# A change to a kernel

A Trainium2 kernel in Tile. Each change is traced through the code before it is run; then its result is given, and at the end why.

## The inputs

From the reference program:

~~~python
D_MODEL = 2048
BATCH = 1
SEQ = 256
DEPTH = 2
N_MIXERS = 4
EPS = 1e-6
CHUNK = 64
RET_HEADS = 8
RET_DK = D_MODEL // RET_HEADS
RET_DV = 2 * RET_DK
RET_IN = 2 * RET_HEADS * RET_DK + 2 * RET_HEADS * RET_DV
ROPE_BASE = 10000.0
CONV_WIDTH = 3
GLA_HEADS = 4
GLA_DK = D_MODEL // 2 // GLA_HEADS
GLA_DV = D_MODEL // GLA_HEADS
GLA_GATE_RANK = 16
GLA_GATE_TAU = 16.0
GLA_IN = 2 * GLA_HEADS * GLA_DK + 2 * GLA_HEADS * GLA_DV + GLA_GATE_RANK
POOL_WINDOWS = (2, 4, 8, 16)
POOL_GROUPS = len(POOL_WINDOWS)
POOL_GROUP = D_MODEL // POOL_GROUPS
D_FF = -(-8 * D_MODEL // (3 * 256)) * 256
N_RET = (DEPTH + 3) // N_MIXERS
N_CONV = (DEPTH + 2) // N_MIXERS
N_GLA = (DEPTH + 1) // N_MIXERS
N_POOL = DEPTH // N_MIXERS
kernel_name = "interleaved_hybrid_ret_conv_gla_pool_adaln"
_drawn_inputs = setup_inputs
def setup_inputs(seed: int = 0) -> dict:
    key = jax.random.key(seed)
    ks = jax.random.split(key, 20)
    D = D_MODEL
    return {
        "x": _normal(ks[0], (BATCH, SEQ, D), 1.0),
        "c": _normal(ks[1], (BATCH, D), 1.0),
        "positions": jnp.broadcast_to(jnp.arange(SEQ, dtype=jnp.int32), (BATCH, SEQ)),
        "w_mod": _normal(ks[2], (DEPTH, D, 6 * D), 0.5 * D ** -0.5),
        "b_mod": _normal(ks[3], (DEPTH, 6 * D), 0.02),
        "norm1_g": 1.0 + _normal(ks[4], (DEPTH, D), 0.02),
        "norm2_g": 1.0 + _normal(ks[5], (DEPTH, D), 0.02),
        "ret_w_in": _normal(ks[6], (N_RET, D, RET_IN), D ** -0.5),
        "ret_w_out": _normal(ks[7], (N_RET, RET_HEADS * RET_DV, D), (RET_HEADS * RET_DV) ** -0.5),
        "conv_w_in": _normal(ks[8], (N_CONV, D, 3 * D), D ** -0.5),
        "conv_w": _normal(ks[9], (N_CONV, CONV_WIDTH, D), CONV_WIDTH ** -0.5),
        "conv_w_out": _normal(ks[10], (N_CONV, D, D), D ** -0.5),
        "gla_w_in": _normal(ks[11], (N_GLA, D, GLA_IN), D ** -0.5),
        "gla_w_gate_up": _normal(ks[12], (N_GLA, GLA_GATE_RANK, GLA_HEADS * GLA_DK), GLA_GATE_RANK ** -0.5),
        "gla_b_gate": _normal(ks[13], (N_GLA, GLA_HEADS * GLA_DK), 0.02),
        "gla_w_out": _normal(ks[14], (N_GLA, GLA_HEADS * GLA_DV, D), (GLA_HEADS * GLA_DV) ** -0.5),
        "pool_w": _normal(ks[15], (N_POOL, POOL_GROUPS, POOL_GROUP, POOL_GROUP), POOL_GROUP ** -0.5),
        "pool_scale": 1.0 + _normal(ks[16], (N_POOL, D), 0.1),
        "ffn_w_in": _normal(ks[17], (DEPTH, D, 2 * D_FF), D ** -0.5),
        "ffn_w_out": _normal(ks[18], (DEPTH, D_FF, D), D_FF ** -0.5),
        "final_g": 1.0 + _normal(ks[19], (D,), 0.02),
    }
def setup_inputs(seed=0):
    import zlib
    import numpy as np
    out = dict(_drawn_inputs(seed))
    spreads = {}
    factors = {'norm1_g': 3.43, 'norm2_g': 6.381, 'final_g': 2.92}
    for name, (base, spread) in spreads.items():
        noise = np.random.default_rng([zlib.crc32(name.encode()), seed]).standard_normal(out[name].shape)
        drawn = base * np.exp(spread * noise) if base else spread * noise
        out[name] = __import__('jax').numpy.asarray(drawn.astype(out[name].dtype))
    for name, factor in factors.items():
        out[name] = (out[name] * factor).astype(out[name].dtype)
    return out
~~~

## The kernel

This version passes the check below. Parts that the changes do not touch are left out, as marked.

~~~python
import math
from contextlib import ExitStack
import numpy as np
import concourse.bass as bass
import concourse.tile as tile
from concourse import mybir
from concourse._compat import with_exitstack
F32 = mybir.dt.float32
F32R = mybir.dt.float32r
I32 = mybir.dt.int32
AF = mybir.ActivationFunctionType
ALU = mybir.AluOpType
PSUM = bass.MemoryType.PSUM
P = 128
D = 2048
S = 256
KT = D // P
DEPTH = 2
EPS = 1e-6
HEADS = 8
DK = 256
DV = 512
DFF = 5632
FT = DFF // P
CONV_W = 3
# ... lines 26 to 34 stand in the diff
TAIL_ROWS = 6
IN_SEVEN, OUT_SEVEN, TURNS_AT, BESIDE_CB, BESIDE_SUMS = (3, 4, 6), ((2, 4, 6), (2, 4, 6)), 2, 40, 48
LAST_TILES = 20, 24
STORE_AT, LOAD_AT = 0, 2
LEAD_RET, LEAD_CONV, LEAD_FFN = 6, 4, 2
AHEAD = 2
MOD_LEAD = 64
MOST = 0.045
MOD_PRIO = -300
# ... lines 44 to 49 stand in the diff
class Group:
    def __init__(self, cols, width=P, ks=range(KT)):
        self.items = [c if isinstance(c, tuple) else (c, width) for c in cols]
        self.cols, self.ks = [c for c, _ in self.items], list(ks)
        self.n = sum(w for _, w in self.items) // P
    def blocks(self):
        return [(k, c, w) for k in self.ks for c, w in self.items]
    def uses(self):
        return [(self, k, c, w) for k in self.ks for c, w in self.items]
def ret_in_groups():
    qkg, v = [], []
    for h in range(HEADS):
        q = [Q0 + h * DK + i * P for i in range(2)]
        k = [K0 + h * DK + i * P for i in range(2)]
        qkg.append([q, k, [(G0 + h * DV, DV)]])
        v.append(Group([V0 + h * DV], DV))
    done = [0] * HEADS
    spans = []
    for heads, (a, b) in SPANS:
        assert all(done[h] == a for h in heads)
        for h in heads:
            done[h] = b
        spans.append(Group([c for h in heads for part in qkg[h] for c in part], ks=range(a, b)))
    rest = [[Group(c, ks=range(done[h], KT)) for c in qkg[h]] for h in range(HEADS)]
    return spans, list(zip(rest, v))
def led(cols):
    return [Group(cols[:LEAD])] + [Group([c]) for c in cols[LEAD:]]
def out_groups(parts, tail, lead):
    cols = [c * P for c in range(KT)]
    out = []
    for ks in parts:
        led = cols[:lead]
        out.append([Group(led, ks=ks[:-tail])] + [Group([c], ks=ks[-tail:]) for c in led])
        out[-1] += [Group([c], ks=ks) for c in cols[lead:]]
# ... lines 84 to 87 left out
def head_rows():
    n = DV // P
    ks = [n * h + i for h in HEAD_ORDER for i in range(n)]
    return [ks[: len(ks) // 2], ks[len(ks) // 2 :]]
def conv_in_groups():
    return led([part * D + j * P for j in range(KT) for part in range(3)])
def ffn_in_groups():
    n = FT // 2
    cols = [[part * DFF + j * P for j in range(s * n, (s + 1) * n) for part in range(2)] for s in range(2)]
    return [led(cols[0]), [Group([c]) for c in cols[1]]]
RET_SPANS, RET_HEADS = ret_in_groups()
FIRST_KS = SPANS[0][1][1]
RET_OUT = out_groups(head_rows(), DV // P, LEAD_RET)
CONV_IN = conv_in_groups()
CONV_OUT = out_groups([range(KT)], 1, LEAD_CONV)[0]
FFN_IN = ffn_in_groups()
FFN_OUT = out_groups(halves(DFF), 2, LEAD_FFN)
# ... lines 105 to 107 left out
        self.cols, self.ks = cols, list(ks)
# ... lines 109 to 115 left out
def last_in():
    n, rows = LAST_TILES[0], [(i, [2 * i, 2 * i + 1]) for i in range(KT // 2)]
    cols = [part * DFF + j * P for j in range(n - 4, n) for part in range(2)]
# ... lines 119 to 121 left out
def last_out(part):
    first, n = part * LAST_TILES[0], LAST_TILES[part]
    order = list(range(n // 2))
    if not part:
        a, b = order[-2:]
        order = order[:5] + [a, order[6], b, order[5], order[7]]
    rows = [(i, [first + 2 * i, first + 2 * i + 1]) for i in order]
    out = []
    for c in range(0, D, 2 * DV):
        cols, rest = [c, c + DV], 0
# ... lines 132 to 155 left out
        for part in range(2):
# ... lines 157 to 166 left out
    at = 0
    for key, i, g in in_use_order():
# ... lines 169 to 183 left out
    return np.ascontiguousarray(np.concatenate(parts, axis=1).astype(np.float32))
@with_exitstack
def trunk(ctx: ExitStack, tc: tile.TileContext, x_in, c_in, pos_in, w_mod, cols_in, gain_in, tab_in, w_all, out):
    nc = tc.nc
    const = ctx.enter_context(tc.tile_pool(name="const", bufs=1))
# ... lines 189 to 192 left out
    def name(s):
        serial[0] += 1
        return f"{s}_{serial[0]}"
    def tmp(tag, shape=(P, S), dtype=F32, pool=work, bufs=None):
        return pool.tile(list(shape), dtype, tag=tag, name=name(tag), bufs=bufs)
    ctx.enter_context(tc.manual_schedule(engines={mybir.EngineType.PE}))
    ones = const.tile([P, P], F32, tag="ones", name="ones")
    nc.vector.memset(ones, 1.0)
    cb = const.tile([P, D], F32, tag="cb", name="cb")
    const.tile([P, BESIDE_CB], F32, tag="beside_cb", name="beside_cb")
    x4 = [const.tile([P, 4, S], F32, tag=f"x{i}", name=f"x{i}") for i in range(0, KT, 4)]
    x = [t[:, j, :] for t in x4 for j in range(4)]
    n_cols = cols_in.shape[1]
    cols = const.tile([P, n_cols], F32, tag="cols", name="cols")
    at = [0]
# ... lines 208 to 214 left out
    tab = const.tile([P, 1 + P], F32, tag="tab", name="tab")
    inv_freq, ident = tab[:, 0:1], tab[:, 1 : 1 + P]
    half = const.tile([P, 2], F32, tag="half", name="half")
# ... lines 218 to 220 left out
    mod_a = [[const.tile([P, KT], F32, tag=f"a{l}{i}", name=f"a{l}{i}") for i in range(2)] for l in range(DEPTH)]
    mod_s = [[const.tile([P, KT], F32, tag=f"s{l}{i}", name=f"s{l}{i}") for i in range(2)] for l in range(DEPTH)]
    mod_g = [[const.tile([P, KT], F32, tag=f"g{l}{i}", name=f"g{l}{i}") for i in range(2)] for l in range(DEPTH)]
    def mod_raw(t, pool=wpool, bufs=RAW_BUFS):
        raw = pool.tile([P, CHUNK], F32, tag="raw", name=name("raw"), bufs=bufs)
        nc.sync.dma_start(raw, w_mod[t])
        return raw
    def modulation(layer, which, j):
        t = layer * 6 * KT + which * KT + j
        raw = mod_raw(t)
        total = tmp("msum", (P, 1), bufs=4)
        with tc.high_priority(offset=MOD_PRIO):
            nc.vector.scalar_tensor_tensor(raw, raw, 1.0, cb, op0=ALU.mult, op1=ALU.mult, accum_out=total)
        b = b_mod[:, t : t + 1]
        norm = 0 if which < SH2 else 1
        if which in (SC1, SC2):
            m = tmp("mcol", (P, 1), bufs=4)
            nc.gpsimd.tensor_scalar(m, total, b, 1.0, op0=ALU.add, op1=ALU.add)
            dst = mod_a[layer][norm][:, j : j + 1]
            nc.gpsimd.tensor_tensor(dst, m, gain[norm][layer][:, j : j + 1], op=ALU.mult)
        else:
            dst = (mod_s if which in (SH1, SH2) else mod_g)[layer][norm][:, j : j + 1]
            nc.gpsimd.tensor_tensor(dst, total, b, op=ALU.add)
    todo = []
    for layer in range(DEPTH):
        order = [GT1, SC2, SH2, GT2] if layer == 0 else [SC1, SH1, GT1, SC2, SH2, GT2]
        todo += [(layer, which, j) for which in order for j in range(KT)]
    n_mod = len(todo)
    todo.reverse()
    first = RET_SPANS[0].n * FIRST_KS
    early = sum(g.n * len(g.ks) for g in RET_SPANS)
    plan_mod = [(early, 0), (1024, 18), (1984, 49), (5184, n_mod)]
    units, allowed = [0], [0.0]
    def paced(n):
        units[0] += n
        due = 0
        for (a, i), (b, j) in zip(plan_mod, plan_mod[1:]):
            if units[0] >= a:
                due = min(j, i + (units[0] - a) * (j - i) // (b - a))
        allowed[0] = min(allowed[0] + n * MOST, 2.0) if n <= 64 else 0.0
        while todo and n_mod - len(todo) < due and allowed[0] >= 1.0:
            allowed[0] -= 1.0
            modulation(*todo.pop())
    def needed(layer, which, last=KT - 1):
        while any(m[:2] == (layer, which) and m[2] <= last for m in todo):
            modulation(*todo.pop())
# ... lines 267 to 293 stand in the diff
        b = [whole[:, i : i + DV] for i in range(0, CHUNK, DV)]
        raw = whole[:, :HALF] if piece in (0, 4) else whole[:, HALF:]
        if piece == 2:
            nc.vector.tensor_tensor(differences, whole[:, DV : 3 * DV], whole[:, : 2 * DV], op=ALU.subtract)
        elif piece == 3:
            raw = differences
        elif piece == 4:
            nc.vector.tensor_tensor(b[1], b[2], differences[:, :DV], op=ALU.subtract)
        elif piece == 5:
            nc.vector.tensor_tensor(b[3], b[3], b[1], op=ALU.subtract)
            raw = b[3]
        width, at = raw.shape[1], HALF * (taken_places[0] % PLACES)
        taken_places[0] += 1
        hi, lo = [t[:, at : at + width] for t in split_weights]
        nc.scalar.copy(hi, raw)
        if between:
            between()
        nc.vector.tensor_tensor(lo, raw, hi.bitcast(F32), op=ALU.subtract)
        ready.append((hi, lo, width))
    taken_places = [0]
    split_weights = [
        wpool.tile([P, PLACES * HALF], F32R, tag=tag, name=tag) for tag in ("hi", "lo")
    ]
    prepared = [0]
    def fits():
        return prepared[0] < len(pieces) and len(ready) + 1 <= PLACES
    def take(group, k, col, width=P):
        assert order.pop() == (group, k, col, width)
        i = place[0] or 0
        if i == 0:
            if place[0] == 0:
                ready.pop(0)
            while len(ready) < 1 + AHEAD * (units[0] >= first) or units[0] >= early and fits():
                n = len(ready)
                prepare()
                if len(ready) == n:
                    break
        place[0] = (i + width) % ready[0][2]
        return [t[:, i : i + width] for t in ready[0][:2]]
    def bank():
        return ps.tile([P, 2, S], F32, tag="bank", name=name("bank"))
    asides, since = [], [0]
    def ticked(n):
        since[0] += n
        if asides and since[0] >= asides[0][0]:
            asides.pop(0)[1]()
            since[0] = 0
    def product(g, act, base=0, before=None, banks=None, last=True):
        fresh = not banks
        banks = banks or [bank() for _ in g.cols]
        for k in g.ks:
            if before:
                before(k)
            h = act[k - base]
            for c, pt in zip(g.cols, banks):
                hi, lo = take(g, k, c)
                nc.tensor.matmul(
                    pt, hi, h, start=fresh and k == g.ks[0], stop=False, skip_group_check=True
                )
                nc.tensor.matmul(
                    pt[:, 1, :], lo, h[:, 0, :], start=False, stop=last and k == g.ks[-1], skip_group_check=True
                )
            ticked(len(g.cols))
        paced(len(g.cols) * len(g.ks))
        return banks
    def thrice(o, x, w, first, last):
        (hi, lo), (w_hi, w_lo) = x, w
        nc.tensor.matmul(o, hi, w_hi, start=first, stop=False)
        nc.tensor.matmul(o, hi, w_lo, start=False, stop=False)
        nc.tensor.matmul(o, lo, w_hi, start=False, stop=last)
    def half_of(h, t):
        return [h[:, i, t * P : (t + 1) * P] for i in range(2)]
# ... lines 366 to 381 stand in the diff
                    by_token(both, hi, lo, h, k == g.ks[0], k == g.ks[-1])
                    at += 4
                    continue
                pt = banks[at // 2][:, at % 2, :]
                first, last = k == g.ks[0] and at % 2 == 0, k == g.ks[-1]
                nc.tensor.matmul(pt, hi, h[:, 0, :], start=first, stop=False, skip_group_check=True)
                nc.tensor.matmul(pt, hi, h[:, 1, :], start=False, stop=False, skip_group_check=True)
                nc.tensor.matmul(pt, lo, h[:, 0, :], start=False, stop=last, skip_group_check=True)
                at += 1
            ticked(g.n)
        paced(g.n * len(g.ks))
        return banks
    def summed(pt, dst=None, at=slice(0, S)):
        low = tmp("low", bufs=2)
        nc.scalar.copy(low[:, at], pt[:, 1, at])
        dst = tmp("sum", bufs=4) if dst is None else dst
        nc.vector.tensor_tensor(dst, pt[:, 0, at], low[:, at], op=ALU.add)
        return dst
    def split(dst, src, at=slice(None)):
        nc.scalar.copy(dst[:, 0, at], src)
        nc.vector.tensor_tensor(dst[:, 1, at], src, dst[:, 0, at].bitcast(F32), op=ALU.subtract)
    def squares(acc, t, tag="acc"):
        if acc is None:
            acc = tmp(tag, bufs=1)
            nc.scalar.activation(acc, t, AF.Square)
        else:
            sq = tmp("sq", bufs=2)
            nc.scalar.activation(sq, t, AF.Square)
            nc.vector.tensor_tensor(acc, acc, sq, op=ALU.add)
        return acc
    def norm_sums(accs, between=None):
        pt = bank()
        for i, acc in enumerate(accs):
            if i and between:
                between()
            for t in range(2):
                nc.tensor.matmul(
                    pt[:, 0, t : t + 1], acc[:, t * P : (t + 1) * P], ones[:, 0:1],
                    start=i == 0 and t == 0, stop=i == len(accs) - 1, skip_group_check=True,
                )
        return pt
    def norm_roots(pt, n):
        return roots_of(pt[:, 0, 0:2], n)
    def roots_of(total, n):
        r = tmp("rs", (P, 2), bufs=4)
        nc.vector.tensor_scalar(r, total, 1.0 / n, EPS, op0=ALU.mult, op1=ALU.add)
        r2 = tmp("rs", (P, 2), bufs=4)
        nc.gpsimd.tensor_tensor(r2, r, half, op=ALU.pow)
        return r2
    def norm_spread(r):
        pb = bank()
        for t in range(2):
            nc.tensor.matmul(
                pb[:, 0, t * P : (t + 1) * P], r[:, t : t + 1].to_broadcast([P, P]), ident, start=True, stop=True
            )
        return pb[:, 0, :]
# ... lines 438 to 463 left out
    def scaled_only(layer, norm, j):
        needed(layer, SC2 if norm else SC1, j)
        a = mod_a[layer][norm][:, j : j + 1]
        high, low = raw_all[:, j, ENDS : ENDS + S], raw_all[:, j, ENDS + S :]
        nc.scalar.activation(high, x[j], AF.Identity, scale=a)
        nc.vector.scalar_tensor_tensor(low, x[j], a, high.bitcast(F32), op0=ALU.mult, op1=ALU.subtract)
    def normed(accs, layer, norm, g):
# ... lines 471 to 475 left out
        banks = [bank().rearrange("p a b -> p (a b)")[:, : S + 2] for _ in g.cols]
        made = [0]
        def more(n):
            while made[0] < n:
                modulated(h[made[0]], made[0], root, layer, norm)
                made[0] += 1
        for k in g.ks:
            high, low = raw_all[:, k, : ENDS + S], raw_all[:, k, ENDS + S :]
# ... lines 484 to 497 left out
        def total(pt, dst=None):
# ... lines 499 to 508 left out
    def output(groups, act, which, last, after=None, base=None):
        layer, gate = which[0], mod_g[which[0]][which[1] == GT2]
        first, *groups = groups
        base, acc = first.ks[0] if base is None else base, None
        banks = product(first, act, base, last=False)
        for j, g in enumerate(groups):
            needed(*which, j)
            col = gate[:, j : j + 1]
            if last and j == KT - 1:
                (pt,) = packed(g, act, base)
                nc.vector.scalar_tensor_tensor(x[j], pt[:, 0, :], col, x[j], op0=ALU.mult, op1=ALU.add)
                acc = [acc, squares(None, x[j], "acc1")]
# ... lines 521 to 527 left out
            if last:
                acc = squares(acc, x[j])
            if after:
                after(j)
    with ExitStack() as inner:
        rm = inner.enter_context(tc.tile_pool(name="rmid", bufs=1))
        def angles():
            both = rm.tile([P, 2, S], I32, tag="mid17", name=name("angles"))
# ... lines 536 to 551 left out
            def turns(turn):
                nc.vector.tensor_scalar(k, ang, 1.0 / two_pi, turn, op0=ALU.mult, op1=ALU.add)
                nc.vector.tensor_scalar(k, k, magic, None, op0=ALU.add)
                nc.vector.tensor_scalar(k, k, -magic, None, op0=ALU.add)
            def rest_of(dst, shift):
                r = ang
                for part in parts:
                    nc.vector.scalar_tensor_tensor(dst, k, -part, r, op0=ALU.mult, op1=ALU.add)
                    r = dst
                if shift:
                    nc.vector.tensor_scalar(r, r, shift, None, op0=ALU.add)
# ... lines 563 to 570 left out
        sin = rm.tile([P, S], F32, tag="sin", name="sin")
        cos = rm.tile([P, S], F32, tag="cos", name="cos")
        ahead = {}
        free, tag_of = [f"mid{n}" for n in range(20)], {}
        def rm_tile(key, dtype=F32):
            tag_of[key] = free.pop(0)
            return rm.tile([P, 2, S], dtype, tag=tag_of[key], name=name("rm"))
        def held(key, pt):
            if key in ahead:
                nc.vector.tensor_tensor(ahead[key], ahead[key], pt, op=ALU.add)
            else:
                ahead[key] = rm_tile(key)
                nc.scalar.copy(ahead[key], pt)
        with tc.tile_pool(name="start", bufs=1) as sp:
            raws_of, totals = {}, {}
            def loaded(which, k):
                if k < KT:
                    raws_of[which, k] = mod_raw(which * KT + k, sp, START_RAWS)
            def reduced(which, k):
                if k < KT:
                    raw = raws_of.pop((which, k))
                    total = totals[which, k] = tmp("msum", (P, 1), bufs=4)
                    nc.vector.scalar_tensor_tensor(raw, raw, 1.0, cb, op0=ALU.mult, op1=ALU.mult, accum_out=total)
            def column(which, k):
                dst = (mod_a if which == SC1 else mod_s)[0][0][:, k : k + 1]
                if which == SC1:
                    scale, bias = gain[0][0][:, k : k + 1], gain_1[:, k : k + 1]
                else:
                    scale, bias = 1.0, b_mod[:, which * KT + k : which * KT + k + 1]
# ... lines 600 to 618 stand in the diff
            def both_reduced(k):
                reduced(SC1, k + 1)
                after_scale(k)
                ahead_of(k + 2)
            def after_scale(k):
                reduced(SH1, k + 1)
                if k % 2 == 0 and k + 2 < KT:
                    norm_two(k // 2 + 1)
            def ahead_of(k):
                loaded(SC1, k)
                loaded(SH1, k)
# ... lines 630 to 701 stand in the diff
                at += steps
            for i, turn in enumerate(angles()):
                due.append((at + (i + 1) * 0.5, turn))
            def more(n):
# ... lines 706 to 719 stand in the diff
                        else:
                            due.append((step[0] + 0.2 * (i - 4), lambda key=key, pt=pt: held(key, pt)))
                    due.sort(key=lambda d: d[0])
                for i, pt in enumerate(span(RET_SPANS[-1])):
                    ahead[4, i] = pt
                while due:
                    due.pop(0)[1]()
        mid = [None] * (4 * HEADS)
        rp = inner.enter_context(tc.tile_pool(name="rpool", bufs=1))
        def rope(s, tag, ours):
            a = tmp("qa", (P, 2, S), pool=rp, bufs=1)
            nc.vector.tensor_tensor(a, s, cos.unsqueeze(1).to_broadcast([P, 2, S]), op=ALU.mult)
            b = s if ours else tmp("qs", (P, 2, S), pool=rp, bufs=1)
            nc.vector.tensor_tensor(b, s, sin.unsqueeze(1).to_broadcast([P, 2, S]), op=ALU.mult)
            nc.vector.tensor_tensor(a[:, 0, :], a[:, 0, :], b[:, 1, :], op=ALU.subtract)
            nc.vector.tensor_tensor(a[:, 1, :], a[:, 1, :], b[:, 0, :], op=ALU.add)
            dst = rp.tile([P, 2, 2, S], F32R, tag=tag, name=name(tag))
            nc.scalar.copy(dst[:, 0, :, :], a)
            nc.vector.tensor_tensor(dst[:, 1, :, :], a, dst[:, 0, :, :].bitcast(F32), op=ALU.subtract)
            return dst
        def gate(s):
# ... lines 741 to 743 left out
        def values(head, g):
            pts = packed(g, h)
            v = rp.tile([P, 2, 2, DV], F32R, tag="v", name=name("v"))
            for t, pt in enumerate(pts):
                o = pt.rearrange("p a b -> p (a b)")
                nc.scalar.copy(v[:, t, 0, :], o)
                nc.vector.tensor_tensor(v[:, t, 1, :], o, v[:, t, 0, :].bitcast(F32), op=ALU.subtract)
            return v
        def scores(head, q, k):
            decay = rp.tile([P, S], F32, tag="decay", name=name("decay"), bufs=1)
            nc.sync.dma_start(decay, tab_in[:, 1 + P + head * S : 1 + P + (head + 1) * S])
            both = []
            for jt in range(2):
                at = slice(jt * P, S)
                n = S - jt * P
                pt = bank()
                for d in range(2):
                    kd = k[:, :, d, jt * P : (jt + 1) * P]
                    nc.tensor.matmul(
                        pt[:, :, at], kd[:, 0, :], q[:, :, d, at], start=d == 0, stop=False, skip_group_check=True
# ... lines 764 to 770 left out
                sp = rp.tile([P, 2, n], F32R, tag=f"sp{jt}", name=name("sp"))
# ... lines 772 to 774 left out
        def mixed(head, both, v, sg):
            total = tmp("osum", (P, 2), bufs=2)
            pts, os = [], []
            def outputs(t):
# ... lines 779 to 781 left out
                for jt in range(t + 1):
                    sp = both[jt][:, :, (t - jt) * P : (t - jt + 1) * P]
# ... lines 784 to 786 left out
                sq = rp.tile([P, DV], F32, tag="o", name=name("sq"), bufs=2)
# ... lines 788 to 806 left out
                    mid[n] = rm_tile(("mid", n), F32R)
                    split(mid[n], turned[i // 2][:, i % 2, :])
            return list(zip(STEPS, [lambda: outputs(0), last_outputs, ends]))
        def pair(head, i):
# ... lines 811 to 813 left out
            sums = packed(g, h)
            for j, pt in enumerate(sums):
                key = (head, i + j)
# ... lines 817 to 823 left out
        def projections(head):
# ... lines 825 to 827 left out
            sp = scores(head, q, k)
# ... lines 829 to 831 left out
        def ret_out(part, last):
            after = (lambda j: scaled_only(0, 1, j)) if last else None
            acc = output(RET_OUT[part], mid, (0, GT1), last, after, base=0)
# ... lines 835 to 843 left out
        acc = ret_out(1, True)
        h = rows_at(0)
    mixing = ctx.enter_context(ExitStack())
    mpool = mixing.enter_context(tc.tile_pool(name="mpool", bufs=1))
    def sums(g):
        (pt,) = product(g, h)
# ... lines 850 to 855 left out
    for part, groups in enumerate(FFN_IN):
        mid = [mpool.tile([P, 2, S], F32R, tag=f"mid{i}", name=name("mid")) for i in range(FT // 2)]
# ... lines 858 to 866 left out
        acc = output(FFN_OUT[part], mid, (0, GT2), part == 1, (lambda j: scaled_only(1, 0, j)) if part else None)
    mid = [mpool.tile([P, 2, S], F32R, tag=f"mid{i}", name=name("mid")) for i in range(KT)]
# ... lines 869 to 888 left out
    acc = output(CONV_OUT, mid, (1, GT1), True, lambda j: scaled_only(1, 1, j))
    mixing.close()
    mpool = ctx.enter_context(tc.tile_pool(name="last", bufs=1))
# ... lines 892 to 895 left out
        return [mpool.tile([P, 2, 2, S], F32R, tag=f"mid{i}", name=name("mid")) for i in range(n // 2)]
# ... lines 897 to 901 left out
        pt = bank().rearrange("p a b -> p (a b)")
# ... lines 903 to 906 left out
    in_cb = const.tile([P, D], F32R, tag="cb", name="in_cb")
# ... lines 908 to 925 left out
    def made_in_sums():
# ... lines 927 to 929 left out
        for i in IN_SEVEN:
            both = tmp("u512", (P, 2, S), pool=mpool, bufs=3)
            for n in range(2):
                k = 2 * i + n
                high, low = [h[k].bitcast(F32)[:, v, :] for v in range(2)]
# ... lines 935 to 943 left out
    def gate_stored():
        needed(1, GT2)
        pt = bank()
        nc.tensor.transpose(pt[:KT, 0, :P], mod_g[1][1], ident)
        row = tmp("row", (KT, P), pool=mpool, bufs=1)
# ... lines 949 to 956 left out
    sums_of = mpool.tile([P, 2], F32, tag="sums", name="sums")
# ... lines 958 to 964 left out
    def added(t, c, pt, last):
        u, xs = tmp("u512", (P, DV), pool=mpool, bufs=3), at(xt[t], c)
        nc.vector.tensor_tensor(u, pt, gate_of[c], op=ALU.mult)
        nc.vector.tensor_tensor(xs, xs, u, op=ALU.add)
        if not last:
            return
        nc.scalar.activation(u, xs, AF.Square, accum_out=total[:, t, c : c + 1])
        if c < 3:
            nc.vector.tensor_tensor(xs, xs, gain_of[c], op=ALU.mult)
        if c == 2:
            some = sums_of[:, t : t + 1]
            nc.gpsimd.tensor_tensor(some, total[:, t, 0:1], total[:, t, 1:2], op=ALU.add)
            nc.gpsimd.tensor_tensor(some, some, total[:, t, 2:3], op=ALU.add)
            nc.gpsimd.tensor_scalar(some, some, 1.0 / D, EPS, op0=ALU.mult, op1=ALU.add)
# ... lines 979 to 1016 left out
    def gathered(groups, act, base, sums, beside=None, mixed=None):
        ours = {(t, j): flat_bank() for t in range(2) for j in range(2)}
        banks, n = [], len(sums)
        for i, g in enumerate(groups):
            if beside:
                beside(i)
            if i == TURNS_AT and waiting:
                waiting.pop(0)()
            if isinstance(g, Seven):
                n -= 1
                banks = banks or [flat_bank() for _ in range(4)]
# ... lines 1028 to 1058 left out
    def last_input(groups, pairs, seven):
        ours, extra = gathered(groups, h, 0, in_sums)
        for (t, j), pt in ours.items():
# ... lines 1062 to 1068 left out
        def turned():
            for n, (dst, of) in enumerate(zip(pairs, seven)):
# ... lines 1071 to 1075 left out
                if of is not None:
                    both = tmp("u512", (P, 2, S), pool=mpool, bufs=3)
# ... lines 1078 to 1082 left out
        waiting.append(turned)
    def last_output(part, c, groups, act, base):
# ... lines 1085 to 1097 left out
        sums = {i: three(v) for i, v in zip(OUT_SEVEN[part], tokens_sums)}
        ours, extra = gathered(groups, act, base, sums, beside, mixed if final else None)
        if final:
            return
        for (t, j), pt in ours.items():
            nc.vector.tensor_tensor(extra[t, j], pt, extra[t, j], op=ALU.add)
        for (t, j), v in extra.items():
            gated(t, c + j, v, MOD_PRIO)
            if part:
                xs, n = at(xt[t], c + j), c + j
                nc.scalar.activation(v, xs, AF.Square, accum_out=total[:, t, n : n + 1])
                nc.vector.tensor_tensor(xs, xs, gain_of[n], op=ALU.mult)
    def first_rows(pairs):
        pending, done = [], 0
        for i, g in enumerate(LAST_FIRSTS):
            pending += [sums(g)] if i else normed(acc, 1, 1, g)
            while len(pending) >= 2:
                both = tmp("u512", (P, 2, S), pool=mpool, bufs=3)
                g1, m = both[:, 0, :], both[:, 1, :]
                silu_times(*pending[:2], g1, m)
                pending = pending[2:]
                split(pairs[done // 2][:, done % 2], m)
                done += 1
            for turn_of in turns[4 * (i - 1) : 4 * i] if i else ():
                turn_of()
    for part in range(2):
        n = LAST_TILES[part] // 2
        mid = mids(LAST_TILES[part]) if part else first_mid
        if not part:
            first_rows(mid[-2:])
            made_in_sums()
        for i, groups in enumerate(LAST_IN[part]):
            due = OUT_SEVEN[part]
            seven = [tokens_sums[due.index(q)] if q in due else None for q in (2 * i, 2 * i + 1)]
            last_input(groups, mid[2 * i : 2 * i + 2], seven)
        act = [mid[k // 2][:, k % 2] for k in range(2 * n)]
        for c, groups in enumerate(LAST_OUT[part]):
            last_output(part, 2 * c, groups, act, part * LAST_TILES[0])
    assert not todo
def kernel(**inputs):
    import concourse.bacc as bacc
    from concourse.bass_utils import run_bass_kernel_spmd
# ... lines 1140 to 1146 stand in the diff
            np.concatenate(
                [columns(a[k]) for k in ("b_mod", "norm1_g", "norm2_g", "conv_w")], axis=1
            )
        ),
        "gain_in": np.ascontiguousarray(a["final_g"].reshape(1, D)),
        "tab_in": table(),
    }
    arrays["w_all"] = laid_out(a)
    nc = bacc.Bacc("TRN2", target_bir_lowering=False, num_devices=1, dynamic_dma_scratch_size=512)
    aps = {
        k: nc.dram_tensor(k, v.shape, mybir.dt.from_np(v.dtype), kind="ExternalInput").ap() for k, v in arrays.items()
    }
    out = nc.dram_tensor("out", (2, P, D), F32, kind="ExternalOutput").ap()
    with tile.TileContext(nc) as tc:
        trunk(
            tc,
            *[aps[k] for k in ("x_in", "c_in", "pos_in", "w_mod", "cols_in", "gain_in", "tab_in", "w_all")],
            out,
        )
    r = run_bass_kernel_spmd(nc, [arrays], core_ids=[0])
    got = r.results[0]["out"]
    return np.ascontiguousarray(got.reshape(S, D))[None]
~~~

## The check

Each version is built for the chip and then run in the instruction-level simulator with its race detector on. The run must end, and the outputs must be finite and agree with the reference within bounds. A version can fail by a data race, a semaphore race, a deadlock, NaN or inf, wrong values, a read of memory that it has not written, or a refusal by the build. The simulator fills memory that was never written with NaN and refuses most reads of bytes that still belong to an earlier tile. Tile gives a tile its slot at its first write; tiles of one tag take their slots in the order in which the code first writes them, while other ready work may be reordered; a deadlock over slots is found when the kernel is built. The race detector takes semaphore waits and drains, with what follows from them, as order. Queue order serves between TensorE's matmuls and transposes, except in the row-tile case below; on another engine it does not order a compute instruction's write after an earlier compute instruction's read, whatever the distance. It also counts as data races, when nothing orders them, two engines on one PSUM bank and 32-partition quadrant, reads included; two matmuls from different row tiles of one tiling mode into one bank and quadrant; and two Pool instructions in which different Q7 cores both read or both write the same 16 partitions, the cores being counted from each operand's start partition. A wait on an engine's compute instruction covers its earlier compute instructions. Most reads of SBUF or PSUM bytes last written under another tensor's name are refused, padding included.

## Change 1, to the kernel above

~~~diff
--- before.py
+++ after.py
@@ -26,9 +26,9 @@
 ROPE_BASE = 10000.0
 CHUNK = 2048
 HALF = 1024
-SPANS = (((0, 1), (0, 2)), ((2, 3), (0, 6)), ((0, 1), (2, 10)), ((2, 3), (6, 12)), ((4,), (0, 16)))
+SPANS = (((0, 1), (0, 2)), ((2, 3), (0, 5)), ((0, 1), (2, 10)), ((2, 3), (5, 13)), ((4,), (0, 16)))
 HEAD_ORDER = (4, 0, 2, 1, 5, 3, 6, 7)
-ROW_STEPS = (1.4, 2.0)
+ROW_STEPS, ROWS_AT, PREPARED = (1.4, 1.8, 2.2), (4, 6), 1.0
 START_RAWS = 4
 LEAD = 6
 ROOTS_AT, SPREAD_AT = 1, 3
@@ -44,6 +44,7 @@
 STEPS = (8, 8, 20)
 RAW_BUFS = 4
 PLACES = 5
+FETCHED, PLAIN, WARM, ADDED = 2, 3, (5, 6), ()
 LEFT, ENDS, EARLIER = 8, 2, 120
 Q0, K0, V0, G0 = 0, HEADS * DK, 2 * HEADS * DK, 2 * HEADS * DK + HEADS * DV
 SH1, SC1, GT1, SH2, SC2, GT2 = range(6)
@@ -267,27 +268,32 @@
     groups = [g for _, _, g in in_use_order()]
     order = [use for g in groups for use in g.uses()]
     order.reverse()
-    ready, place, raws, fetched, n_fetched = [], [None], [], [], [0]
+    ready, place, raws, fetched, n_fetched = [], [None], [], {}, [0]
     in_seven, n = set(), 0
     for g in groups:
         if isinstance(g, Seven):
             in_seven.add(n // CHUNK)
         n += g.n * P * len(g.ks)
-    pieces = [(i, p) for i in range(w_all.shape[0]) for p in ((2, 3, 4, 5) if i in in_seven else (0, 1))]
+    pieces = [(i, p) for i in range(PLAIN, w_all.shape[0]) for p in ((2, 3, 4, 5) if i in in_seven else (0, 1))]
     def fetch():
         raw = wpool.tile([P, CHUNK], F32, tag="raw", name=name("raw"), bufs=RAW_BUFS)
         nc.sync.dma_start(raw, w_all[n_fetched[0]])
+        fetched[n_fetched[0]] = raw
         n_fetched[0] += 1
-        fetched.append(raw)
+    fulls, used = {}, [0]
+    def next_raw(i=None):
+        i = used[0] if i is None else i
+        used[0] += i < PLAIN
+        while n_fetched[0] <= i + (FETCHED if i < PLAIN else 0):
+            fetch()
+        return fetched.pop(i)
     def prepare(between=None):
         if prepared[0] == len(pieces):
             return
-        _, piece = pieces[prepared[0]]
+        index, piece = pieces[prepared[0]]
         prepared[0] += 1
         if piece in (0, 2):
-            if not fetched:
-                fetch()
-            raws[:] = [fetched.pop(0)]
+            raws[:] = [next_raw(index)]
             while first <= units[0] < early and len(fetched) < RAW_BUFS - 1 and n_fetched[0] < w_all.shape[0]:
                 fetch()
         whole = raws[0]
@@ -366,16 +372,31 @@
     def by_token(banks, hi, lo, h, first, last, halves=range(2)):
         for t in halves:
             thrice(banks[t], half_of(h, t), (hi, lo), first, last)
-    def packed(g, act, base=0, before=None, between=None, banks=None):
+    def packed(g, act, base=0, before=None, between=None, banks=None, plain=()):
         banks = banks or [bank() for _ in range((g.n + 1) // 2)]
         for k in g.ks:
             if before:
                 before(k)
             h = act[k - base]
-            at = 0
+            at, raw, o = 0, next_raw() if k in plain else None, 0
             for i, (c, width) in enumerate(g.items):
                 if between and i == len(g.items) // 2:
                     between(k)
+                if raw is not None:
+                    assert order.pop() == (g, k, c, width)
+                    w, o = raw[:, o : o + width], o + width
+                    first, last = k == g.ks[0] and at % 2 == 0, k == g.ks[-1]
+                    if width == DV:
+                        for t in range(2):
+                            both = banks[at // 2 + t].rearrange("p a b -> p (a b)")
+                            nc.tensor.matmul(both, fulls[k][:, t * P : (t + 1) * P], w, start=first, stop=last)
+                        at += 4
+                        continue
+                    nc.tensor.matmul(
+                        banks[at // 2][:, at % 2, :], w, fulls[k], start=first, stop=last, skip_group_check=True
+                    )
+                    at += 1
+                    continue
                 hi, lo = take(g, k, c, width)
                 if width == DV:
                     both = [v.rearrange("p a b -> p (a b)") for v in banks[at // 2 : at // 2 + 2]]
@@ -600,19 +621,19 @@
                 nc.scalar.activation(dst, totals.pop((which, k)), AF.Identity, bias=bias, scale=scale)
                 return dst
             normed_x = {}
-            def norm_two(i):
+            def norm_two(i, n=2):
                 t = normed_x[i] = rm.tile([P, 2, S], F32, tag=f"mid{18 + i % 2}", name=name("two"))
-                both = x4[i // 2][:, 2 * (i % 2) : 2 * (i % 2) + 2, :]
-                nc.vector.tensor_tensor(t, both, rb.unsqueeze(1).to_broadcast([P, 2, S]), op=ALU.mult)
+                for j in range(0, 2, n):
+                    both = x4[i // 2][:, 2 * (i % 2) + j : 2 * (i % 2) + j + n, :]
+                    nc.vector.tensor_tensor(
+                        t[:, j : j + n, :], both, rb.unsqueeze(1).to_broadcast([P, n, S]), op=ALU.mult
+                    )
             def row(k):
                 a, b = (column(SC1, k), column(SH1, k)) if k else first_cols
                 t = normed_x[k // 2][:, k % 2, :]
-                full = tmp("u", bufs=3)
-                if k:
-                    nc.scalar.activation(full, t, AF.Identity, bias=b, scale=a)
-                else:
-                    nc.vector.tensor_scalar(full, t, a, b, op0=ALU.mult, op1=ALU.add)
-                nc.scalar.activation(h[k][:, 0, :], t, AF.Identity, bias=b, scale=a)
+                full = fulls[k] = tmp("u", bufs=3)
+                nc.scalar.activation(full, t, AF.Identity, bias=b, scale=a)
+                nc.scalar.copy(h[k][:, 0, :], full)
                 return lambda: nc.vector.tensor_tensor(
                     h[k][:, 1, :], full, h[k][:, 0, :].bitcast(F32), op=ALU.subtract
                 )
@@ -630,72 +651,97 @@
                 if k < FIRST_KS + 2:
                     fetch()
             with tc.manual_schedule(engines={mybir.EngineType.DVE, mybir.EngineType.Activation}):
-                c_row = sp.tile([1, D], F32, tag="raw", name=name("raw"), bufs=START_RAWS)
-                nc.sync.dma_start(c_row, c_in)
+                nc.sync.dma_start(cb[0:4, : 2 * S + 4], c_in)
+                loaded(SC1, 0)
                 for i in range(4):
                     nc.sync.dma_start(x4[i], x_in[:, 4 * i : 4 * i + 4, :])
-                loaded(SC1, 0)
-                nc.sync.dma_start(cols, cols_in)
+                    if i == 0:
+                        nc.sync.dma_start(cols, cols_in)
                 loaded(SH1, 0)
+                fetch()
                 nc.sync.dma_start(tab, tab_in[:, : 1 + P])
-                fetch()
                 nc.scalar.activation(half, half, AF.Silu)
                 nc.vector.memset(half, -0.5)
-                eps = const.tile([P, 1], F32, tag="eps", name="eps")
-                nc.vector.memset(eps, EPS)
+                part = rm.tile([P, P], F32, tag="mid17", name="part")
+                nc.vector.memset(part, 1.0 / D)
                 ahead_of(1)
-                spread_c = []
-                for i in range(0, D, 2 * S):
-                    pt = bank().rearrange("p a b -> p (a b)")
-                    nc.tensor.matmul(pt, ones[0:1, :], c_row[:, i : i + 2 * S], start=True, stop=True)
-                    spread_c.append(pt)
+                idle = bank()
+                def kept_warm(n):
+                    for _ in range(n):
+                        nc.tensor.matmul(idle[:, 0, :P], ones, ones, start=True, stop=True)
+                kept_warm(WARM[0])
+                c_parts = [rm.tile([P, 2 * S], F32R, tag=f"mid{12 + i}", name=f"c_parts{i}") for i in range(2)]
+                chosen = rm.tile([P, 4, P], F32R, tag="mid15", name="chosen")
+                c_rows, unit = cb[0:4, : 2 * S], cb[0:4, 2 * S : 2 * S + 4]
+                nc.vector.tensor_copy(chosen[0:4, :, :], unit.unsqueeze(2).to_broadcast([4, 4, P]))
+                nc.scalar.copy(c_parts[0][0:4, :], c_rows)
+                nc.vector.tensor_tensor(
+                    c_parts[1][0:4, :], c_rows, c_parts[0][0:4, :].bitcast(F32), op=ALU.subtract
+                )
+                spread_c = [bank().rearrange("p a b -> p (a b)") for _ in range(4)]
+                for i, pt in enumerate(spread_c):
+                    for n in range(2):
+                        nc.tensor.matmul(pt, chosen[0:4, i, :], c_parts[n][0:4, :], start=n == 0, stop=n == 1)
+                kept_warm(WARM[1])
+                mean = bank()[:, 0, :]
+                sq = [rm.tile([P, 2, S], F32, tag=f"mid{n}", name=name("sq")) for n in range(8)]
+                half_x = [x4[n // 2][:, 2 * (n % 2) : 2 * (n % 2) + 2, :] for n in range(8)]
+                def square(n, on_dve=False):
+                    if on_dve:
+                        nc.vector.tensor_tensor(sq[n], half_x[n], half_x[n], op=ALU.mult)
+                    else:
+                        nc.scalar.activation(sq[n], half_x[n], AF.Square)
+                def summed_squares(n):
+                    for j in range(2):
+                        nc.tensor.matmul(
+                            mean, part, sq[n][:, j, :],
+                            start=n == 0 and j == 0, stop=n == 7 and j == 1, skip_group_check=True,
+                        )
                 def silu(i):
                     nc.scalar.activation(cb[:, 2 * S * i : 2 * S * i + 2 * S], spread_c[i], AF.Silu)
-                def square(i):
-                    sq = [rm.tile([P, 2, S], F32, tag=f"mid{2 * i + n}", name=name("sq")) for n in range(2)]
-                    for n in range(2):
-                        nc.scalar.activation(sq[n], x4[i][:, 2 * n : 2 * n + 2, :], AF.Square)
-                    return sq
-                def added(a, b):
-                    for n in range(2):
-                        nc.vector.tensor_tensor(a[n], a[n], b[n], op=ALU.add)
-                acc = square(0)
-                for i in range(1, 4):
-                    added(acc, square(i))
+                gain_1 = const.tile([P, KT], F32, tag="gain1", name="gain1")
                 for i in range(4):
                     silu(i)
-                nc.vector.tensor_tensor(acc[0], acc[0], acc[1], op=ALU.add)
-                nc.vector.tensor_tensor(acc[0][:, 0, :], acc[0][:, 0, :], acc[0][:, 1, :], op=ALU.add)
-                pt = norm_sums([acc[0][:, 0, :]])
+                square(0, True)
+                square(1, True)
                 reduced(SC1, 0)
-                gain_1 = const.tile([P, KT], F32, tag="gain1", name="gain1")
                 nc.vector.scalar_tensor_tensor(
                     gain_1, b_mod[:, SC1 * KT : (SC1 + 1) * KT], 1.0, gain[0][0], op0=ALU.add, op1=ALU.mult
                 )
+                for n in range(2, 8):
+                    square(n)
+                first_cols = [column(SC1, 0)]
+                for n in (4, 6):
+                    nc.vector.tensor_tensor(sq[n + 1], sq[n], sq[n + 1], op=ALU.add)
+                for n in (0, 1, 2, 3, 5, 7):
+                    summed_squares(n)
                 reduced(SH1, 0)
-                mean = tmp("rs", (P, 2), bufs=4)
-                nc.scalar.activation(mean, pt[:, 0, 0:2], AF.Identity, bias=eps, scale=1.0 / D)
-                first_cols = [column(SC1, 0)]
-                r = tmp("rs", (P, 2), bufs=4)
-                nc.gpsimd.tensor_tensor(r, mean, half, op=ALU.pow)
                 rb = tmp("rb", bufs=1)
-                nc.scalar.copy(rb, norm_spread(r))
-                norm_two(0)
+                nc.vector.tensor_scalar(rb, mean, EPS, None, op0=ALU.add)
+                nc.scalar.activation(rb, rb, AF.Sqrt)
+                nc.vector.reciprocal(rb, rb)
                 first_cols.append(column(SH1, 0))
+                norm_two(0, 1)
+                lows = {0: row(0)}
                 banks = [bank() for _ in range(8)]
                 def before(k):
-                    low = []
-                    prepare(lambda: low.append(row(k)))
-                    low[0]()
-                pts = packed(RET_SPANS[0], h, before=before, between=both_reduced, banks=banks)
-                prepare()
-                prepare()
+                    if k:
+                        lows[k] = row(k)
+                def between(k):
+                    lows[k]()
+                    both_reduced(k)
+                    if k == FIRST_KS - 1 and PLAIN == FIRST_KS:
+                        prepare()
+                        prepare()
+                pts = packed(RET_SPANS[0], h, before=before, between=between, banks=banks, plain=range(FIRST_KS))
                 for i, pt in enumerate(pts):
                     held(divmod(i, 4), pt)
             due, step = [], [0.0]
-            at = 0.0
+            at, plain_rows = 0.0, range(PLAIN - FIRST_KS)
+            if plain_rows:
+                due += [(len(plain_rows) - PREPARED + 0.5 * i, prepare) for i in range(2)]
             for k in range(FIRST_KS, KT):
-                steps = ROW_STEPS[k >= SPANS[1][1][1]]
+                steps = ROW_STEPS[(k >= ROWS_AT[0]) + (k >= ROWS_AT[1])]
                 due.append((at, lambda k=k: (row(k)(), ahead_of(k + 2))))
                 due.append((at + steps / 3, lambda k=k: reduced(SC1, k + 1)))
                 due.append((at + steps * 2 / 3, lambda k=k: after_scale(k)))
@@ -706,14 +752,16 @@
                 while due and step[0] >= due[0][0]:
                     due.pop(0)[1]()
                 step[0] += n / (2.0 * HEADS)
-            def span(g):
+            due.sort(key=lambda d: d[0])
+            def span(g, plain=()):
                 n = g.n // 2
                 return packed(
-                    g, h, before=lambda k: more(n), between=lambda k: more(n), banks=[bank() for _ in range(n)]
+                    g, h, before=lambda k: more(n), between=lambda k: more(n), banks=[bank() for _ in range(n)],
+                    plain=plain,
                 )
             with tc.manual_schedule(engines={mybir.EngineType.DVE, mybir.EngineType.Activation}):
                 for (heads, _), g in zip(SPANS[1:-1], RET_SPANS[1:-1]):
-                    for i, pt in enumerate(span(g)):
+                    for i, pt in enumerate(span(g, plain_rows if g is RET_SPANS[1] else ())):
                         key = (heads[i // 4], i % 4)
                         if key not in ahead or i < 4:
                             held(key, pt)
@@ -1140,7 +1188,7 @@
     a = {k: np.asarray(v) for k, v in inputs.items()}
     arrays = {
         "x_in": np.ascontiguousarray(a["x"][0].T.reshape(KT, P, S).transpose(1, 0, 2)),
-        "c_in": np.ascontiguousarray(a["c"]),
+        "c_in": np.concatenate([a["c"].reshape(4, D // 4), np.eye(4, dtype=np.float32)], 1),
         "pos_in": np.ascontiguousarray(a["positions"]),
         "w_mod": np.ascontiguousarray(a["w_mod"].transpose(0, 2, 1)).reshape(DEPTH * 6 * KT, P, D),
         "cols_in": np.ascontiguousarray(
~~~

### Trace

1. Hunks in order.
   - Constants: `SPANS` ends move to (0, 5) and (5, 13). `ROW_STEPS` becomes three values with `ROWS_AT`, and `FETCHED, PLAIN, WARM, ADDED` are new.
   - Weights: `fetched` becomes a dict, `next_raw` is new, `pieces` starts at chunk 3; tag "raw", 4 slots.
   - `packed`: a `plain` path with fp32 weights from `raw` and activations from `fulls[k]`.
   - `norm_two` and `row`: halves of a mid18/19 tile; `fulls[k]` in tag "u" (3 slots), and `h[k][:, 0, :]` copied from it.
   - Start: c arrives as [4, 516] in `cb[0:4]`; `part`, `c_parts`, `chosen`, `sq` in mid tags; PSUM tiles `idle`, four `spread_c`, `mean`; root by Sqrt and reciprocal.
   - Row schedule: new `at` times, two `prepare` entries, a sort.
   - `span` takes `plain`. Host: `c_in` is concatenated with an identity.

2. Chunk layout against the plain reads. A head has items 128·4 + 512 = 1024 columns, so two heads give 2048 per k, exactly `CHUNK`. Chunk 0 is span 0 k=0, chunk 1 is span 0 k=1, chunk 2 is span 1 k=0. `plain=range(FIRST_KS)` covers two, `plain_rows = range(PLAIN - FIRST_KS)` = range(1) the third. `o` advances 128,...,512 to 2048, and the assert pops the same uses. `place[0]` stays None, so the first `take` starts at chunk 3, piece 0. This closes.

3. Raw slots, 4 in wpool. The explicit `fetch()` gives chunk 0 and `ahead_of(1)` gives chunk 1. At k=0 `next_raw` has i=0, and `n_fetched[0] <= 2` fetches chunk 2. `between(0)` reaches `ahead_of(2)` and fetches chunk 3. At k=1, i=1: 4 <= 3 is false. `between(1)` fetches chunk 4 into chunk 0's slot, whose matmuls are already written. At span 1, `due` has `prepare` at 0.0 and 0.5. It pops chunk 3; units is 32, equal to `first`, so one more fetch, chunk 5, takes chunk 1's slot after its readers. i=2 pops chunk 2. No wait cycle.

4. Tag "u", 3 slots. Does `fulls[0]` survive until span 1 k=0? Rows 0, 1 and 2 take three slots; row 2 is due at 0.0. Row 3 is due at 1.4, and the calls during k=0 see 0.0 and 0.5, so it comes after k=0's matmuls. In the printed lines this closes; some users of the tag may be left out.

5. The start. `cb[0:4, : 2 * S + 4]` is loaded, then read into `chosen` and `c_parts`. Chosen row i is one at partition i, so `pt` is row i of c spread over 128 partitions; K is 4, all operands at partition 0. `silu` overwrites `cb` after these reads as a tracked dependency. `part` is 1/D and the sum over sixteen x rows gives the mean square in every partition. The n list 0, 1, 2, 3, 5, 7 counts 4 and 6 once through the adds into 5 and 7. Start is at n=0, stop at n=7. The six PSUM tiles are each 2 KiB, and all are read or idle before the eight span banks need the slots; one DVE input comes from PSUM. `rb` is 1/sqrt(mean + EPS). Nothing fails here.

6. Plain matmuls. For width 128 the output is `banks[at // 2][:, at % 2, :]` with start only on the even half, which clears the bank's bits once; the odd half overwrites where bits are clear, as the Trainium skill's page on PSUM states. Width 512 fills one bank per token half, at = 4 giving banks 2 and 3. In span 1, k=0 is plain and k=1 onward uses hi/lo without start. Consistent.

7. Row timing. Question: is each row written before the span that reads it? `more` fires entries with `step[0] >= due[0][0]`, then adds n/16. For a two-head span g.n = 16 and n = 8, so 0.5 per call. `packed` calls it in `before` and once in `between` (i == 5 of 10 items), the plain path included. Each k therefore costs 1.0.
   Row due times: row 2 at 0, row 3 at 1.4, row 4 at 2.8. Then 1.8 steps for k=4 and 5: row 5 at 4.6, row 6 at 6.4. Then 2.2: row 7 at 8.6, row 8 at 10.8, row 9 at 13.0, row 10 at 15.2, row 11 at 17.4, row 12 at 19.6, row 13 at 21.8, row 15 at 26.2.

8. Demand. Span 1, k=0..4, has `before` at steps 0..4: row 2 at 2, row 3 at 3, row 4 at 4, all written. It ends at 5.0. Span 2, heads 0 and 1, k=2..9, has `before(k)` at 5 + (k - 2). k=5 is at 8 (4.6), k=6 at 9 (6.4), k=7 at 10 (8.6), k=8 at 11 (10.8). k=9 is at 12.0, with `between` at 12.5, while row 9 is due at 13.0. Call count: 2·5 + 2·7 = 24 calls, 24·0.5 = 12.0. The row fires only at span 3's first `before`, step 13.

9. Does anything else write `h[9]` earlier? `row` is called for k=0 and 1 at the start, and otherwise only from the `due` entries. `ahead_of`, `reduced` and `after_scale` load and reduce modulation columns or fill `normed_x`, not `h`. So span 2's k=9 emits `take` and then the matmuls with `h = act[9]` before `row(9)` exists in the program. Tile then sees a read with no earlier writer, and orders the later write after it. The old times closed: a span 1 of six k put k=9 at step 13, and row 9 was due at 5.6 + 3·2.0 = 11.6. The shortening to (0, 5) together with 1.8 and 2.2 steps breaks it.

10. Remaining rows. Span 3, k=5..12, runs at 13..20: row 10 at 18 (15.2), row 11 at 19 (17.4), row 12 at 20 (19.6). Span 4 has n = 4, so 0.5 per k from 21: k=13 at 27.5 (21.8), k=15 at 28.5 (26.2). Only row 9 is late. The definition of `h` is left out. If it is a part of a larger tile, bytes of row 9 are unwritten at that point; if its own tile, it has no slot yet.

11. Weighing. The start, raw slots and plain path close. Row 9 is read by span 2's matmuls before any instruction that writes it, certain on every schedule, since the emission order itself is wrong. The forecast is a read of never-written memory; NaN in heads 0 and 1 would be the same fault seen one step later.

Verdict before the run: it reads memory that it has not written, or goes out of bounds (chance of passing: 4 in 100).

### Result

The version read memory that it had not written, or went out of bounds.

~~~text
RuntimeError: Attempt to read data for sbuf tensor h_99 (id: 29) accessed memory that's uninitialized
~~~

## Why change 1 failed

Another version passed the same check. Against the failing version (the hunks that bear on the fault; 5 others are left out):

~~~diff
--- before.py
+++ after.py
@@ -736,27 +757,31 @@
                 pts = packed(RET_SPANS[0], h, before=before, between=between, banks=banks, plain=range(FIRST_KS))
                 for i, pt in enumerate(pts):
                     held(divmod(i, 4), pt)
+            def row_due(k):
+                lows[k] = row(k)
+                lows[k]()
+                ahead_of(k + 2)
             due, step = [], [0.0]
             at, plain_rows = 0.0, range(PLAIN - FIRST_KS)
             if plain_rows:
                 due += [(len(plain_rows) - PREPARED + 0.5 * i, prepare) for i in range(2)]
             for k in range(FIRST_KS, KT):
                 steps = ROW_STEPS[(k >= ROWS_AT[0]) + (k >= ROWS_AT[1])]
-                due.append((at, lambda k=k: (row(k)(), ahead_of(k + 2))))
+                due.append((at, lambda k=k: row_due(k)))
                 due.append((at + steps / 3, lambda k=k: reduced(SC1, k + 1)))
                 due.append((at + steps * 2 / 3, lambda k=k: after_scale(k)))
                 at += steps
             for i, turn in enumerate(angles()):
                 due.append((at + (i + 1) * 0.5, turn))
-            def more(n):
-                while due and step[0] >= due[0][0]:
+            def more(n, needed=0):
+                while due and (step[0] >= due[0][0] or needed >= max(lows) + 1):
                     due.pop(0)[1]()
                 step[0] += n / (2.0 * HEADS)
             due.sort(key=lambda d: d[0])
             def span(g, plain=()):
                 n = g.n // 2
                 return packed(
-                    g, h, before=lambda k: more(n), between=lambda k: more(n), banks=[bank() for _ in range(n)],
+                    g, h, before=lambda k: more(n, k), between=lambda k: more(n), banks=[bank() for _ in range(n)],
                     plain=plain,
                 )
             with tc.manual_schedule(engines={mybir.EngineType.DVE, mybir.EngineType.Activation}):
~~~

From row 2 on, a row of `h` is written in these spans only when `more` pops its `due` entry, and nothing ties that clock to the k being multiplied. With `ROW_STEPS` (1.4, 1.8, 2.2) and `ROWS_AT` (4, 6), rows 2 to 9 fall due at 0, 1.4, 2.8, 4.6, 6.4, 8.6, 10.8 and 13.0. A two-head span calls `more(8)` twice per k, 0.5 each. Span 1, now (0, 5), ends at 5.0, so span 2's `before(9)` comes at 12.0 and its `between(9)` at 12.5. Both precede 13.0, so the matmuls on `act[9]` are emitted before `row(9)`. No earlier instruction writes those bytes. The message names `h_99` but no row; row 9 is likely, being the only late one. The rule is the checker's refusal of unwritten reads, and the ordering comes from the code.

The repair passes k: `before=lambda k: more(n, k)`. `more` also pops while `needed >= max(lows) + 1`, and `row_due` records each row in `lows`. At k=9 `max(lows)` is 8, so entries pop in order until row 9 exists. That cures the fault whatever the values in `SPANS` and `ROW_STEPS`. A chip would be harmed too (not run): the code puts TensorE's read ahead of the write, so it would multiply whatever bytes lay there.

The trace in hindsight. The forecast was right. Step 8 decided it, with step 7's due times: `before(9)` at 12.0 against a row due at 13.0. Recounted, 2·5 + 2·7 = 24 calls of 0.5 give 12.0. The old kernel's figures hold as well: row 9 at 11.6, needed at 13. Step 10's claim that only row 9 is late survives: row 8 is due at 10.8 for 11, row 12 at 19.6 for 20, and row 13 at 21.8 for 27.5. Step 10 left open how `h` is allocated, and step 4 left unseen users of tag "u". The message settles that the bytes had an address and were uninitialized. The printed hunk of the passing version keeps the `plain` calls; its other hunks are not shown, so what the run proves of the raw slots and of the Sqrt path cannot be read here.

To carry over. When a change retunes a step-paced emission schedule or the k ranges of the loops that advance it, tabulate each row's due step against the step of its first reader for every k, unless the code forces the row before the read.
